# A change to a kernel

A Trainium2 kernel in raw Bass. Each change is traced through the code before it is run; then its result is given, and at the end why.

## The inputs

From the reference program:

~~~python
D_MODEL = 1024
BATCH = 1
SEQ = 256
DEPTH = 1
CHUNK = 64
EPS = 1e-6
GLA_HEADS = 4
GLA_DK = 64
GLA_DV = 128
GLA_GATE_RANK = 16
GLA_GATE_TAU = 16.0
GLA_GATE_BIAS_INIT = 2.0
ATT_HEADS = 8
ATT_DH = 64
N_BACK_CHUNKS = 8
BAND_CHUNKS = N_BACK_CHUNKS + 1
REL_CLIP = 256
MASK_VALUE = -1e30
N_EXPERTS = 32
TOP_K = 4
D_FF = D_MODEL
SWIGLU_ALPHA = 1.702
SWIGLU_LIMIT = 7.0
MOE_BLOCK = 256
GLA_QK_W = GLA_HEADS * GLA_DK
GLA_V_W = GLA_HEADS * GLA_DV
ATT_W = ATT_HEADS * ATT_DH
MIX_W = GLA_V_W + ATT_W
IN_SIZES = (GLA_QK_W, GLA_QK_W, GLA_V_W, GLA_GATE_RANK, GLA_V_W, ATT_W, ATT_W, ATT_W)
IN_W = sum(IN_SIZES)
IN_SPLITS = [int(s) for s in np.cumsum(IN_SIZES)[:-1]]
kernel_name = "hybrid_gla_bandattn_moe_block"
_drawn_inputs = setup_inputs
def setup_inputs(seed: int = 0) -> dict:
    key = jax.random.key(seed)
    ks = jax.random.split(key, 17)
    f32 = jnp.float32
    L, D = DEPTH, D_MODEL
    nrm = lambda k, shape, s: jax.random.normal(k, shape, f32) * s
    return {
        "x": nrm(ks[0], (BATCH, SEQ, D), 1.0),
        "norm1_g": 1.0 + nrm(ks[1], (L, D), 0.02),
        "w_in": nrm(ks[2], (L, D, IN_W), D ** -0.5),
        "gla_gate_up": nrm(ks[3], (L, GLA_GATE_RANK, GLA_QK_W), GLA_GATE_RANK ** -0.5),
        "gla_gate_bias": GLA_GATE_BIAS_INIT + nrm(ks[4], (L, GLA_QK_W), 0.1),
        "gla_norm_g": 1.0 + nrm(ks[5], (L, GLA_DV), 0.02),
        "q_norm_g": 1.0 + nrm(ks[6], (L, ATT_DH), 0.02),
        "k_norm_g": 1.0 + nrm(ks[7], (L, ATT_DH), 0.02),
        "rel_bias": nrm(ks[8], (L, ATT_HEADS, 2 * REL_CLIP + 1), 0.3),
        "w_out": nrm(ks[9], (L, MIX_W, D), MIX_W ** -0.5),
        "norm2_g": 1.0 + nrm(ks[10], (L, D), 0.02),
        "router_w": nrm(ks[11], (L, D, N_EXPERTS), D ** -0.5),
        "router_b": nrm(ks[12], (L, N_EXPERTS), 0.01),
        "moe_w_in": nrm(ks[13], (L, N_EXPERTS, D, 2 * D_FF), D ** -0.5),
        "moe_b_in": nrm(ks[14], (L, N_EXPERTS, 2 * D_FF), 0.01),
        "moe_w_out": nrm(ks[15], (L, N_EXPERTS, D_FF, D), D_FF ** -0.5),
        "moe_b_out": nrm(ks[16], (L, N_EXPERTS, D), 0.01),
    }
def setup_inputs(seed=0):
    import zlib
    import numpy as np
    out = dict(_drawn_inputs(seed))
    spreads = {}
    factors = {'q_norm_g': 3.012,
     'k_norm_g': 8.0,
     'moe_b_in': 8.0,
     'moe_b_out': 8.0,
     'gla_norm_g': 2.912,
     'router_b': 2.815}
    for name, (base, spread) in spreads.items():
        noise = np.random.default_rng([zlib.crc32(name.encode()), seed]).standard_normal(out[name].shape)
        drawn = base * np.exp(spread * noise) if base else spread * noise
        out[name] = __import__('jax').numpy.asarray(drawn.astype(out[name].dtype))
    for name, factor in factors.items():
        out[name] = (out[name] * factor).astype(out[name].dtype)
    return out
~~~

## The kernel

This version passes the check below. Parts that the changes do not touch are left out, as marked.

~~~python
from contextlib import ExitStack
import concourse.bass as bass
from concourse import mybir
P = 128
D = 1024
S = 256
T = S // P
CHUNK = 64
NCH = S // CHUNK
KD = D // P
EPS = 1e-6
GH, GDK, GDV, GRANK, GTAU = 4, 64, 128, 16, 16.0
AH, ADH = 8, 64
REL_CLIP = 256
MASK_VALUE = -1e30
NE, TOPK, F = 32, 4, 1024
ALPHA, LIMIT = 1.702, 7.0
GROUP = 512
UNITS = 4
SPLITS = 3
AQ, AK, AV, GQK, GV, OG = range(6)
GROUP_COL = (1552, 2064, 2576, 0, 512, 1040)
LR_COL = 1024
SLOTS = 64
ROUNDS = S // SLOTS
PAIRS = 2
EPI = 2 * PAIRS
ITERS = NE // EPI
SPARE_F = 2048
ROWS_IN, ROWS_OUT = 2, 4
CHUNK_F = ROWS_IN * 2 * F
RING = 8
IN_CHUNKS = 2 * KD // ROWS_IN
JOB_CHUNKS = IN_CHUNKS + 2 * KD // ROWS_OUT
ITER_CHUNKS = PAIRS * JOB_CHUNKS
EXTRA = 2
FIRST_EXTRA = RING - EXTRA
F32 = mybir.dt.float32
F32R = mybir.dt.float32r
BF16 = mybir.dt.bfloat16
I32 = mybir.dt.int32
U32 = mybir.dt.uint32
ALU = mybir.AluOpType
ACT = mybir.ActivationFunctionType
AX = mybir.AxisListType.X
def build(nc, x, norm1_g, w_in, gla_gate_up, gla_gate_bias, gla_norm_g, q_norm_g, k_norm_g,
          rel_bias, w_out, norm2_g, router_w, router_b, moe_w_in, moe_b_in, moe_w_out,
          moe_b_out, out):
    with ExitStack() as ctx:
        def sb(name, shape, dt=F32):
            return ctx.enter_context(nc.sbuf_tensor(name, shape, dt))
        def sem(name):
            return ctx.enter_context(nc.semaphore(name))
        with nc.sbuf_tensor("split_parts", [P, 5 * SPARE_F], F32R) as split_parts:
            parts = split_parts[:, :]
        ring = sb("ring", [P, RING, CHUNK_F])
        acc = sb("acc", [P, T, D])
        area = sb("area", [P, 15104])
# ... lines 59 to 61 left out
        before = sb("before", [P, P])
# ... lines 63 to 82 left out
        def part(base, off, *dims):
            n = 1
            for d in dims:
                n *= d
            v = base[:, off:off + n]
            if len(dims) == 1:
                return v
            names = "abc"[:len(dims)]
            return v.rearrange("p (%s) -> p %s" % (" ".join(names), " ".join(names)),
                               **{c: d for c, d in zip(names, dims)})
        def split_part(off, *dims):
            return part(parts, off, *dims)
# ... lines 95 to 126 left out
        w_buf = [part(spare, (12 + 2 * (g % 2)) * SPARE_F, KD, GROUP) for g in range(6)]
        w_out_sb = part(spare, 12 * SPARE_F, KD, D)
        extra = [part(area, at, CHUNK_F) for at in (0, 9216)]
        glu_c = part(area, 0, 2, GROUP)
        sig = part(area, 1024, 2, GROUP)
        lin_c = part(area, 2048, 2, GROUP)
        act_t = part(area, 3072, 2, GROUP)
# ... lines 134 to 139 left out
        actT = part(area, 9216, KD, P)
# ... lines 141 to 149 left out
        bank = [ctx.enter_context(nc.psum_tensor(f"bank{i}", [P, 512], F32)) for i in range(8)]
# ... lines 151 to 156 left out
        w_out_full = [sem(f"w_out_full{b}") for b in range(2)]
        extra_full = [sem(f"extra_full{i}") for i in range(EXTRA)]
        ring_full = [sem(f"ring_full{s}") for s in range(RING)]
        result_ready = sem("result_ready")
        pool_step, ident_ready, consts_ready, bias_split = map(sem, ("pool_step", "ident_ready", "consts_ready", "bias_split"))
        vec_step, act_step = sem("vec_step"), sem("act_step")
        sq1, root1, rstd1 = map(sem, ("sq1", "root1", "rstd1"))
# ... lines 164 to 190 left out
        gated_ready, bias_pick_ready = map(sem, ("gated_ready", "bias_pick_ready"))
        chunks_used, route_ready, pack_psum, pack_ready, hidden_psum = map(
            sem, ("chunks_used", "route_ready", "pack_psum", "pack_ready", "hidden_psum"))
        glu_clipped, lin_clipped, sig_ready, glu_ready, hidden_ready = map(
            sem, ("glu_clipped", "lin_clipped", "sig_ready", "glu_ready", "hidden_ready"))
        hiddenT_psum, hiddenT_ready, gatherT_psum, gatherT_ready = map(
            sem, ("hiddenT_psum", "hiddenT_ready", "gatherT_psum", "gatherT_ready"))
        y_psum, y_ready, comb_psum, comb_added = map(sem, ("y_psum", "y_ready", "comb_psum", "comb_added"))
        G1, G2, GN, GQ, GK, G2ROW = 0, KD, 2 * KD, 2 * KD + 1, 2 * KD + 2, 2 * KD + 3
        block = ctx.enter_context(nc.Block())
        def flag_column(quad, rnd):
            return (rnd - 1) * ITERS + quad
        def all_rounds(eng, run, no_more=None):
            run(0, 0, 0)
            with eng.Fori(1, ITERS) as it:
                run(it, it, 0)
            eng.wait_ge(flags_ready, 1)
            with eng.If(eng.value_load(flags[0:1, 24:25], min_val=0, max_val=1) != 0):
                done = eng.alloc_register("iterations_done")
                eng.reg_mov(done, ITERS)
                for rnd in range(1, ROUNDS):
                    with eng.Fori(0, ITERS) as quad:
                        col = eng.snap(quad + (rnd - 1) * ITERS)
                        flag = eng.value_load(flags[0:1, bass.ds(col, 1)], min_val=0, max_val=1)
                        with eng.If(flag != 0):
                            it = eng.snap(done, min_val=ITERS, max_val=ITERS * ROUNDS)
                            run(it, quad, rnd)
                            eng.reg_add(done, done, 1)
                        with eng.Else():
                            eng.nop()
                        eng.nop()
            with eng.Else():
                if no_more:
                    no_more()
                eng.nop()
            eng.nop()
        @block.sync
        def _(sp):
            for t in range(T):
                sp.dma_start(acc[:, t, :], x[0, t * P:(t + 1) * P, :]).then_inc(x_in[t], 16)
            def load_group(g):
                c = GROUP_COL[g]
                sp.dma_start(w_buf[g], w_in[0, :, c:c + GROUP].rearrange("(k p) n -> p k n", p=P))\
                    .then_inc(w_in_full[g], 16)
            def fill(buf, full, quad, c):
                job, r = divmod(c, JOB_CHUNKS)
                if r < IN_CHUNKS:
                    k, e = divmod(r, 2)
                    rows = slice(k * ROWS_IN * P, (k + 1) * ROWS_IN * P)
                    src = moe_w_in[0, bass.ds(quad * EPI + 2 * job + e, 1), rows, :]
                    src = src.rearrange("a (p b) f -> p a (b f)", b=ROWS_IN)
                else:
                    k, e = divmod(r - IN_CHUNKS, 2)
                    rows = slice(k * ROWS_OUT * P, (k + 1) * ROWS_OUT * P)
                    src = moe_w_out[0, bass.ds(quad * EPI + 2 * job + e, 1), rows, :]
                    src = src.rearrange("a (p b) d -> p a (b d)", b=ROWS_OUT)
                sp.dma_start(buf.rearrange("p (a f) -> p a f", a=1), src).then_inc(full, 16)
            def fill_ring(slot, quad, c):
                fill(ring[:, slot, :], ring_full[slot], quad, c)
            def fill_extra(i):
                fill(extra[i], extra_full[i], 0, FIRST_EXTRA + i)
            for i in range(4):
                c = GROUP_COL[0]
# ... lines 254 to 275 left out
            for i in range(3):
                rows = slice(32 * i, 32 * i + 32)
                sp.dma_start(b_in_raw[rows, :], moe_b_in[0]).then_inc(bias_in, 16)
                sp.dma_start(b_out_raw[rows, :], moe_b_out[0]).then_inc(bias_in, 16)
            def load_w_out(b):
                sp.dma_start(w_out_sb[:, 4 * b:4 * b + 4, :],
                             w_out[0, b * 512:(b + 1) * 512, :].rearrange("(k p) n -> p k n", p=P))\
                    .then_inc(w_out_full[b], 16)
# ... lines 284 to 303 left out
            sp.wait_ge(h2_ready, 2)
            fill_extra(1)
            def run(it, quad, rnd):
                first = isinstance(it, int)
                for c in range(RING if first else 0, ITER_CHUNKS):
                    if first and FIRST_EXTRA + RING <= c < 2 * RING:
                        continue
                    sp.wait_ge(chunks_used, it * ITER_CHUNKS + c - RING + 1)
                    fill_ring(c % RING, quad, c)
            def store(n):
                dh, t = divmod(n, 2)
                cols = slice(dh * GROUP, (dh + 1) * GROUP)
                sp.dma_start(out[0, t * P:(t + 1) * P, cols], acc[:, t, cols]).then_inc(out_stored, 16)
            def store_after_round_0():
                for n in range(4):
                    sp.wait_ge(comb_added, 4 * PAIRS * ITERS - 3 + n)
                    store(n)
            all_rounds(sp, run, store_after_round_0)
# ... lines 322 to 329 left out
        def _(pool):
            steps = [0]
            def step(ins):
                steps[0] += 1
                ins.then_inc(pool_step, 1)
                pool.wait_ge(pool_step, steps[0])
            step(pool.memset(ident[:, :], 0.0))
            step(pool.memset(eps[:, :], EPS))
            pool.affine_select(out=ident[:, :], in_=ident[:, :], compare_op=ALU.not_equal, fill=1.0,
                               base=0, pattern=[[-1, P]], channel_multiplier=1).then_inc(ident_ready, 1)
            pool.wait_ge(ident_ready, 1)
            step(pool.memset(ones[:, :], 1.0))
            step(pool.memset(lrT[0:32, :], 1.0))
# ... lines 343 to 360 left out
            step(pool.memset(expert_diff[96:128, :], -5.0))
            pool.memset(bias_parts[96:128, :], 0.0).then_inc(consts_ready, 1)
            pool.wait_ge(bias_in, 96)
            for n in range(3):
                parts_of = bias_parts[:, n * D:(n + 1) * D]
                raw = b_in_raw[:, n * D:(n + 1) * D] if n < 2 else b_out_raw
                step(pool.tensor_copy(parts_of[0:96, :], raw[0:96, :]))
                step(pool.tensor_tensor(bias_rest[0:96, :], raw[0:96, :], parts_of[0:96, :], ALU.subtract))
                step(pool.tensor_copy(parts_of[0:64, :], bias_rest[0:64, :]))
                ins = pool.tensor_tensor(parts_of[0:32, :], bias_rest[0:32, :], parts_of[0:32, :], ALU.subtract)
# ... lines 371 to 374 left out
        def _(act):
            act.dma_start(params[0:8, :], norm1_g[0].rearrange("(k p) -> k p", p=P)).then_inc(g1_in, 16)
            units = [0]
            def high_parts(count):
                for n in range(units[0], units[0] + count):
                    g, i = divmod(n, UNITS)
                    act.wait_ge(w_in_full[g] if g else w_first_full[i], 16)
                    if n >= SPLITS:
                        act.wait_ge(units_used, n - SPLITS + 1)
                    act.activation(w_high[n % SPLITS], w_buf[g][:, 2 * i:2 * i + 2, :], ACT.Copy)\
                        .then_inc(w_high_ready, 1)
                units[0] += count
            def hT_high_part(n):
                half, t = divmod(n, 2)
                act.wait_ge(hT_written, n + 1)
                act.activation(hT_high[:, 4 * half:4 * half + 4, t * P:(t + 1) * P],
                               hT[:, 4 * half:4 * half + 4, t * P:(t + 1) * P], ACT.Copy)\
                    .then_inc(hT_high_ready, 1)
# ... lines 393 to 405 left out
            act.wait_ge(sq1, 2)
            act.activation(stat[:, 2:4], stat[:, 0:2], ACT.Sqrt, bias=eps[:, 0:1], scale=1.0 / D).then_inc(root1, 1)
            high_parts(4)
            act.wait_ge(rstd1, 1)
            def project_out(g):
                act.wait_ge(units_used, UNITS * (g + 1))
                for t in range(T):
                    act.activation(proj[:, t, g * GROUP:(g + 1) * GROUP], bank[4 + 2 * (g % 2) + t][:, :],
                                   ACT.Copy, scale=stat[:, t:t + 1]).then_inc(proj_ready, 1)
            def squares(g):
                act.wait_ge(proj_ready, 2 * g + 2)
                if g:
                    act.wait_ge(qk_summed, 2 * g)
                for t in range(T):
                    act.activation(square[:, t * GROUP:(t + 1) * GROUP], proj[:, t, g * GROUP:(g + 1) * GROUP],
                                   ACT.Square).then_inc(qk_squared, 1)
                act.wait_ge(qk_summed, 2 * g + 2)
                act.activation(stat[:, 32 + 16 * g:48 + 16 * g], stat[:, 64 + 16 * g:80 + 16 * g], ACT.Sqrt,
                               bias=eps[:, 0:1], scale=1.0 / ADH).then_inc(qk_root, 1)
            project_out(AQ)
            squares(0)
# ... lines 427 to 451 left out
            def exps(t):
                act.wait_ge(max_ready, t + 1)
                for h in range(AH):
                    ins = act.activation(scores[t][:, h, :], scores[t][:, h, :], ACT.Exp,
                                         bias=stat[:, 8 + 8 * t + h:9 + 8 * t + h],
                                         accum_out=stat[:, 96 + 8 * t + h:97 + 8 * t + h])
                ins.then_inc(exp_ready, 1)
# ... lines 459 to 471 left out
            act.activation(decay_tok, bank[4][:, :].rearrange("p (t n) -> p t n", t=T), ACT.Exp,
                           scale=1.0 / GTAU).then_inc(rev_exp, 1)
            act.activation(stat[:, 24:32], bank[5][:, 0:8], ACT.Exp, scale=1.0 / GTAU).then_inc(rev_exp, 1)
            high_parts(1)
            exps(1)
# ... lines 477 to 482 left out
            act.wait_ge(bias_split, 1)
            act.activation(out_gate, proj[:, :, 5 * GROUP:6 * GROUP], ACT.Sigmoid).then_inc(gate_sig, 1)
            for n in range(4):
                act.wait_ge(probT_psum, n + 3)
# ... lines 487 to 500 left out
            for n in range(2):
                act.wait_ge(glaT_psum, n + 1)
                act.activation(mixT[:, 2 * n:2 * n + 2, :], bank[4 + n][:, :].rearrange("p (a b) -> p a b", a=2),
                               ACT.Copy, scale=gains[:, GN:GN + 1]).then_inc(glaT_ready, 1)
            for t in range(T):
                act.wait_ge(x1_ready, (2, 4)[t])
# ... lines 507 to 522 left out
            def run(it, quad, rnd):
                for a in range(PAIRS):
                    j = it * PAIRS + a
                    for hf in range(2):
                        act.wait_ge(glu_clipped, 2 * j + hf + 1)
                        act.activation(sig[:, hf, :], glu_c[:, hf, :], ACT.Sigmoid, scale=ALPHA)\
                            .then_inc(sig_ready, 1)
                    for hf in range(2):
                        act.wait_ge(hiddenT_psum, 2 * j + hf + 1)
                        act.activation(actT[:, 4 * hf:4 * hf + 4, :],
                                       bank[4 + hf][:, :].rearrange("p (a b) -> p a b", a=4), ACT.Copy)\
                            .then_inc(hiddenT_ready, 1)
                    act.wait_ge(gatherT_psum, j + 1)
                    act.activation(gatherT, bank[0][:, 0:S], ACT.Copy).then_inc(gatherT_ready, 1)
                    for dh in range(2):
                        act.wait_ge(y_psum, 2 * j + dh + 1)
                        act.activation(y_sb[:, dh, :], bank[6 + dh][:, :], ACT.Copy).then_inc(y_ready, 1)
            all_rounds(act, run)
        @block.vector
        def _(dve):
            steps = [0]
            def step(ins):
                steps[0] += 1
                ins.then_inc(vec_step, 1)
                dve.wait_ge(vec_step, steps[0])
# ... lines 548 to 551 left out
            def low_parts(count):
                for n in range(units[0], units[0] + count):
                    g, i = divmod(n, UNITS)
                    dve.wait_ge(w_high_ready, n + 1)
                    dve.tensor_tensor(w_low[n % SPLITS], w_buf[g][:, 2 * i:2 * i + 2, :], w_high[n % SPLITS],
                                      ALU.subtract)\
                        .then_inc(w_low_ready, 1)
                units[0] += count
            def hT_quarter(n):
                half, t = divmod(n, 2)
                dve.wait_ge(hT_psum, n + 1)
                g = gains[:, G1 + 4 * half:G1 + 4 * half + 4].unsqueeze(2)
                dve.tensor_tensor(hT[:, 4 * half:4 * half + 4, t * P:(t + 1) * P],
                                  bank[2 * t + half][:, :].rearrange("p (c s) -> p c s", c=4),
                                  g.to_broadcast([P, 4, P]), ALU.mult).then_inc(hT_written, 1)
            def hT_low_part(n):
                half, t = divmod(n, 2)
                dve.wait_ge(hT_high_ready, n + 1)
                at = slice(4 * half, 4 * half + 4), slice(t * P, (t + 1) * P)
                dve.tensor_tensor(hT_low[:, at[0], at[1]], hT[:, at[0], at[1]], hT_high[:, at[0], at[1]],
                                  ALU.subtract).then_inc(hT_low_ready, 1)
# ... lines 573 to 634 left out
            def scale_probs(t):
                dve.wait_ge(exp_ready, t + 1)
                r = stat[:, 96 + 8 * t:104 + 8 * t]
                step(dve.reciprocal(r, r))
                dve.tensor_tensor(scores[t], scores[t], r.unsqueeze(2).to_broadcast([P, AH, P * (t + 1)]), ALU.mult)\
                    .then_inc(prob_ready, 1)
# ... lines 641 to 687 left out
            def residual(t, dh):
                dve.wait_ge(mix_psum, 2 * t + dh + 1)
                v = acc[:, t, dh * GROUP:(dh + 1) * GROUP]
                dve.tensor_tensor(v, bank[(6, 7, 0, 1)[2 * t + dh]][:, :], v, ALU.add).then_inc(x1_ready, 1)
            def x1_turned(t):
                dve.wait_ge(x1T_psum, 2 * t + 2)
                dve.tensor_copy(x1T[:, 4:8, t * P:(t + 1) * P], bank[3 + 2 * t][:, :].rearrange("p (a b) -> p a b", a=4))\
                    .then_inc(x1T_dve, 1)
            def rms(t):
                dve.wait_ge(root2, t + 1)
                dve.reciprocal(stat[:, t:t + 1], stat[:, 2 + t:3 + t]).then_inc(rstd2, 1)
            def split_rest(t):
                dve.wait_ge(part0_ready, t + 1)
                dve.scalar_tensor_tensor(h2_rest, acc[:, t, :], stat[:, t:t + 1], h2_parts[0][:, t, :],
                                         ALU.mult, ALU.subtract).then_inc(rest_ready, 1)
            def split_last(t):
                dve.wait_ge(part1_ready, t + 1)
                dve.tensor_tensor(h2_parts[2][:, t, :], h2_rest, h2_parts[1][:, t, :], ALU.subtract)\
                    .then_inc(h2_ready, 1)
# ... lines 707 to 721 left out
            def pick_biases(a, quad):
                dve.tensor_scalar(bias_pick[a], expert_diff[:, :], pair_first[:, bass.ds(quad * PAIRS + a, 1)], None,
                                  ALU.is_equal).then_inc(bias_pick_ready, 1)
# ... lines 725 to 747 left out
            def find_rounds():
                step(dve.tensor_reduce(counts[0:1, 32:40], bank[5][0:1, 0:NE].rearrange("p (q e) -> p q e", e=EPI),
                                       AX, ALU.max))
                for r in range(1, ROUNDS):
                    dve.tensor_scalar(flags[0:1, flag_column(0, r):flag_column(0, r) + ITERS], counts[0:1, 32:40],
                                      float(SLOTS * r), None, ALU.is_gt)
                step(dve.tensor_reduce(counts[0:1, 40:41], counts[0:1, 32:40], AX, ALU.max))
                dve.tensor_scalar(flags[0:1, 24:25], counts[0:1, 40:41], float(SLOTS), None, ALU.is_gt)\
                    .then_inc(flags_ready, 1)
            def spread_gates():
# ... lines 758 to 769 left out
                step(ins)
            def route(j, a, quad, rnd, gated):
                for e in range(2):
                    for t in range(T):
                        n = quad * EPI + 2 * a + e
                        at = slot_of[:, t, rnd, bass.ds(n, 1)]
                        if gated:
                            ins = dve.tensor_scalar(pick_gated[a][:, t, e * SLOTS:(e + 1) * SLOTS], slot_iota[:, :],
                                                    at, gates[:, t, bass.ds(n, 1)], ALU.is_equal, ALU.mult)
                        else:
                            ins = dve.tensor_scalar(pick[a][:, t, e * SLOTS:(e + 1) * SLOTS], slot_iota[:, :],
                                                    at, None, ALU.is_equal)
                ins.then_inc(gated_ready if gated else route_ready, 1)
            def packed(j, a, halves=(0, 1)):
                for n in halves:
                    dve.wait_ge(pack_psum, 2 * j + n + 1)
                    g = gains[:, G2ROW + 4 * n:G2ROW + 4 * n + 4].unsqueeze(2)
                    dve.tensor_tensor(xeT[a][:, 4 * n:4 * n + 4, :], bank[6 + n][:, :].rearrange("p (c s) -> p c s", c=4),
                                      g.to_broadcast([P, 4, P]), ALU.mult).then_inc(pack_ready, 1)
            def hidden(j):
                for hf in range(2):
                    dve.wait_ge(hidden_psum, 4 * j + 2 * hf + 1)
                    dve.tensor_scalar(glu_c[:, hf, :], bank[hf][:, :], LIMIT, None, ALU.min).then_inc(glu_clipped, 1)
                    dve.wait_ge(hidden_psum, 4 * j + 2 * hf + 2)
                    dve.tensor_scalar(lin_c[:, hf, :], bank[2 + hf][:, :], LIMIT, -LIMIT, ALU.min, ALU.max)\
                        .then_inc(lin_clipped, 1)
                for hf in range(2):
                    dve.wait_ge(sig_ready, 2 * j + hf + 1)
                    dve.tensor_tensor(sig[:, hf, :], glu_c[:, hf, :], sig[:, hf, :], ALU.mult).then_inc(glu_ready, 1)
                    dve.wait_ge(glu_ready, 2 * j + hf + 1)
                    dve.scalar_tensor_tensor(act_t[:, hf, :], lin_c[:, hf, :], 1.0, sig[:, hf, :], ALU.add, ALU.mult)\
                        .then_inc(hidden_ready, 1)
            def combine(j):
                for n in range(4):
                    dh, t = divmod(n, 2)
                    dve.wait_ge(comb_psum, 3 * j + max(n, 1))
                    v = acc[:, t, dh * GROUP:(dh + 1) * GROUP]
                    dve.tensor_tensor(v, bank[4 + n][:, :], v, ALU.add).then_inc(comb_added, 1)
            def run(it, quad, rnd):
                j = it * PAIRS
                first = isinstance(it, int)
                if not first:
                    dve.wait_ge(comb_psum, 3 * j)
                    pick_biases(0, quad)
                route(j, 0, quad, rnd, False)
                if first:
                    packed(0, 0, (0,))
                    spread_gates()
                    find_rounds()
                pick_biases(1, quad)
                route(j + 1, 1, quad, rnd, False)
                route(j, 0, quad, rnd, True)
                route(j + 1, 1, quad, rnd, True)
                packed(j, 0, (1,) if first else (0, 1))
                hidden(j)
                packed(j + 1, 1)
                combine(j)
                hidden(j + 1)
                combine(j + 1)
# ... lines 829 to 831 left out
        def _(pe):
# ... lines 833 to 835 left out
            for half in range(2):
                for t in range(T):
# ... lines 838 to 841 left out
                    ins.then_inc(hT_psum, 1)
            def project(g, middle=None):
                if g >= 2:
                    pe.wait_ge(proj_ready, 2 * (g - 1))
# ... lines 846 to 876 left out
            def turn_low_rank():
                pe.wait_ge(low_rank_ready, 2)
                for t in range(T):
                    ins = pe.transpose(bank[1][0:GRANK, t * P:(t + 1) * P], low_rank[:, t, :], ident[:, :])
                ins.then_inc(lrT_psum, 1)
# ... lines 882 to 978 left out
            def mix(t, first_k, cols=(0, 1)):
                for dh in cols:
                    for k in range(first_k, first_k + 4):
                        ins = pe.matmul(bank[(6, 7, 0, 1)[2 * t + dh]][:, :], mixT[:, k, t * P:(t + 1) * P],
                                        w_out_sb[:, k, dh * GROUP:(dh + 1) * GROUP], start=(k == 4), stop=(k == 3))
                    if first_k == 0:
                        ins.then_inc(mix_psum, 1)
                    elif t == 1 and dh == 1:
                        ins.then_inc(att_mixed, 1)
            def turn_x1(t, half):
                pe.wait_ge(x1_ready, 2 * t + half + 1)
                for k in range(4 * half, 4 * half + 4):
                    ins = pe.transpose(bank[2 + 2 * t + half][:, (k % 4) * P:(k % 4 + 1) * P],
                                       acc[:, t, k * P:(k + 1) * P], ident[:, :])
                ins.then_inc(x1T_psum, 1)
            def logits(t):
                pe.wait_ge(x1T_act, t + 1)
                for k in range(KD):
                    if k == 4:
                        pe.wait_ge(x1T_dve, t + 1)
                    ins = pe.matmul(bank[6 + t][:, 0:NE], x1T[:, k, t * P:(t + 1) * P], w_router[:, k, :],
                                    start=(k == 0), stop=(k == KD - 1))
                ins.then_inc(logit_psum, 1)
# ... lines 1002 to 1029 left out
            pe.matmul(bank[4][:, NE:2 * NE], ones[:, :], mask[:, 0, :], start=True, stop=False)
            pe.matmul(bank[4][:, NE:2 * NE], before[:, :], mask[:, 1, :], start=False, stop=True).then_inc(rank_psum, 1)
            def pack(j, a, first, halves=(0, 1)):
                pe.wait_ge(route_ready, j + 1)
                if first:
                    pe.wait_ge(h2_ready, 2)
                elif a == 0:
                    pe.wait_ge(comb_added, 4 * j)
                for c in range(4 * halves[0], 4 * halves[-1] + 4):
                    rows, b = divmod(c, ROWS_IN)
                    cols = slice(rows * ROWS_IN * P + b, (rows + 1) * ROWS_IN * P, ROWS_IN)
                    for t in range(T):
                        for i in range(3):
                            ins = pe.matmul(bank[6 + c // 4][:, (c % 4) * P:(c % 4 + 1) * P],
                                            h2_parts[i][:, t, cols], pick[a][:, t, :],
                                            start=(t == 0 and i == 0), stop=(t == T - 1 and i == 2))
                            if a == 1 and c == 0 and t == 0 and i == 0:
                                ins.then_inc(chunks_used, 1)
                    if c % 4 == 3:
                        ins.then_inc(pack_psum, 1)
            def chunk(c, first):
                return extra[c - FIRST_EXTRA] if first and FIRST_EXTRA <= c < RING else ring[:, c % RING, :]
            def arrived(it, c, first):
                if first and FIRST_EXTRA <= c < RING:
                    pe.wait_ge(extra_full[c - FIRST_EXTRA], 16)
                    return
                fills = c // RING + (1 if c % RING < FIRST_EXTRA else 0)
                pe.wait_ge(ring_full[c % RING], it * (16 * (ITER_CHUNKS // RING)) + 16 * fills)
            def hidden_bias(j, a, first):
                pe.wait_ge(bias_pick_ready, j + 1)
                if first:
# ... lines 1061 to 1064 left out
                else:
                    pe.wait_ge(hidden_ready, 2 * j)
                    pe.wait_ge(gatherT_ready, j)
                for n in range(4):
                    pe.matmul(bank[n][:, :], bias_pick[a], bias_parts[:, n * GROUP:(n + 1) * GROUP],
                              start=True, stop=False, skip_group_check=True)
            def up(it, j, a, first):
                hidden_bias(j, a, first)
                if first:
                    pack(j, 0, True, (0,))
                for k in range(KD):
                    if first and k == KD // 2:
                        pack(j, 0, True, (1,))
                    if k % (KD // 2) == 0:
                        pe.wait_ge(pack_ready, 2 * j + 1 + 2 * k // KD)
                    rows, b = divmod(k, ROWS_IN)
                    c = a * JOB_CHUNKS + 2 * rows
                    if b == 0:
                        arrived(it, c, first)
                        arrived(it, c + 1, first)
                    for n in (0, 2, 1, 3):
                        for e in range(2):
                            f = b * 2 * F + n * GROUP
                            ins = pe.matmul(bank[n][64 * e:64 * e + 64, :], xeT[a][:, k, 64 * e:64 * e + 64],
                                            chunk(c + e, first)[:, f:f + GROUP],
                                            start=False, stop=(k == KD - 1), skip_group_check=True)
                            if b == ROWS_IN - 1 and n == 3 and (e == 0 or k < KD - 1):
                                ins.then_inc(chunks_used, 1)
                        if k == KD - 1:
                            ins.then_inc(hidden_psum, 1)
            def turn(j, a, first):
                if not first:
                    pe.wait_ge(comb_added, 4 * j)
                for hf in range(2):
                    pe.wait_ge(hidden_ready, 2 * j + hf + 1)
                    for i in range(4):
                        ins = pe.transpose(bank[4 + hf][:, i * P:(i + 1) * P], act_t[:, hf, i::ROWS_OUT], ident[:, :])
                        if a == 1 and hf == 0 and i == 0:
                            ins.then_inc(chunks_used, 1)
                    ins.then_inc(hiddenT_psum, 1)
                pe.wait_ge(gated_ready, j + 1)
                for t in range(T):
                    ins = pe.transpose(bank[0][:, t * P:(t + 1) * P], pick_gated[a][:, t, :], ident[:, :])
                ins.then_inc(gatherT_psum, 1)
            def down(it, j, a, first):
                pe.wait_ge(pack_ready, 2 * j + 4 if a == 0 else 2 * j + 2)
                pe.wait_ge(hiddenT_ready, 2 * j + 2)
                for dh in range(2):
                    c0 = 2 * D + dh * GROUP
                    pe.matmul(bank[6 + dh][:, :], bias_pick[a], bias_parts[:, c0:c0 + GROUP],
                              start=True, stop=False, skip_group_check=True)
                for k in range(KD):
                    rows, b = divmod(k, ROWS_OUT)
                    c = a * JOB_CHUNKS + IN_CHUNKS + 2 * rows
                    if b == 0:
                        arrived(it, c, False)
                        arrived(it, c + 1, False)
                    for dh in range(2):
                        for e in range(2):
                            f = b * D + dh * GROUP
                            ins = pe.matmul(bank[6 + dh][64 * e:64 * e + 64, :], actT[:, k, 64 * e:64 * e + 64],
                                            ring[:, (c + e) % RING, f:f + GROUP], start=False, stop=(k == KD - 1),
                                            skip_group_check=True)
                            if b == ROWS_OUT - 1 and dh == 1 and (e == 0 or k < KD - 1):
                                ins.then_inc(chunks_used, 1)
                        if k == KD - 1:
                            ins.then_inc(y_psum, 1)
            def spread(j):
                pe.wait_ge(gatherT_ready, j + 1)
                for n in range(4):
                    dh, t = divmod(n, 2)
                    pe.wait_ge(y_ready, 2 * j + 1 + dh)
                    ins = pe.matmul(bank[4 + n][:, :], gatherT[:, t * P:(t + 1) * P], y_sb[:, dh, :],
                                    start=True, stop=True)
                    ins.then_inc(comb_psum if n else chunks_used, 1)
            def run(it, quad, rnd):
                first = isinstance(it, int)
                j = it * PAIRS
                if not first:
                    pack(j, 0, False)
                up(it, j, 0, first)
                pack(j + 1, 1, False)
                turn(j, 0, first)
                down(it, j, 0, first)
                spread(j)
                up(it, j + 1, 1, False)
                turn(j + 1, 1, False)
                down(it, j + 1, 1, False)
                spread(j + 1)
            all_rounds(pe, run)
_INS = ['x', 'norm1_g', 'w_in', 'gla_gate_up', 'gla_gate_bias', 'gla_norm_g', 'q_norm_g', 'k_norm_g',
        'rel_bias', 'w_out', 'norm2_g', 'router_w', 'router_b', 'moe_w_in', 'moe_b_in', 'moe_w_out', 'moe_b_out']
_OUTS = [((1, S, D), 'float32')]
def kernel(**inputs):
# ... lines 1159 to 1164 left out
    for name in _INS:
        a = _np.ascontiguousarray(inputs[name])
        arrays[f"in_{name}_dram"] = a
        args.append(nc.dram_tensor(f"in_{name}_dram", a.shape, _mybir.dt.from_np(a.dtype), kind="ExternalInput").ap())
    for i, (shape, dtype) in enumerate(_OUTS):
        dt = _mybir.dt.from_np(_np.dtype(dtype))
        args.append(nc.dram_tensor(f"out_{i}_dram", shape, dt, kind="ExternalOutput").ap())
# ... lines 1172 to 1175 left out
~~~

## The check

Each version is built for the chip and then run in the instruction-level simulator with its race detector on. The run must end, and the outputs must be finite and agree with the reference within bounds. A version can fail by a data race, a semaphore race, a deadlock, NaN or inf, wrong values, a read of memory that it has not written, or a refusal by the build. The simulator fills memory that was never written with NaN and refuses most reads of bytes that still belong to an earlier tile.

## Change 1, to the kernel above

~~~diff
--- before.py
+++ after.py
@@ -1,3 +1,4 @@
+import math
 from contextlib import ExitStack
 import concourse.bass as bass
 from concourse import mybir
@@ -15,6 +16,7 @@
 MASK_VALUE = -1e30
 NE, TOPK, F = 32, 4, 1024
 ALPHA, LIMIT = 1.702, 7.0
+SIG_LIMIT = 1.0 / (1.0 + math.exp(-ALPHA * LIMIT))
 GROUP = 512
 UNITS = 4
 SPLITS = 3
@@ -34,6 +36,7 @@
 JOB_CHUNKS = IN_CHUNKS + 2 * KD // ROWS_OUT
 ITER_CHUNKS = PAIRS * JOB_CHUNKS
 EXTRA = 2
+HALVED = (JOB_CHUNKS + IN_CHUNKS - 2, JOB_CHUNKS + IN_CHUNKS - 1, 2 * JOB_CHUNKS - 2, 2 * JOB_CHUNKS - 1)
 FIRST_EXTRA = RING - EXTRA
 F32 = mybir.dt.float32
 F32R = mybir.dt.float32r
@@ -127,7 +130,6 @@
         w_buf = [part(spare, (12 + 2 * (g % 2)) * SPARE_F, KD, GROUP) for g in range(6)]
         w_out_sb = part(spare, 12 * SPARE_F, KD, D)
         extra = [part(area, at, CHUNK_F) for at in (0, 9216)]
-        glu_c = part(area, 0, 2, GROUP)
         sig = part(area, 1024, 2, GROUP)
         lin_c = part(area, 2048, 2, GROUP)
         act_t = part(area, 3072, 2, GROUP)
@@ -157,6 +159,7 @@
         w_out_full = [sem(f"w_out_full{b}") for b in range(2)]
         extra_full = [sem(f"extra_full{i}") for i in range(EXTRA)]
         ring_full = [sem(f"ring_full{s}") for s in range(RING)]
+        half_full = {c: sem(f"half_full{c}") for c in HALVED}
         result_ready = sem("result_ready")
         pool_step, ident_ready, consts_ready, bias_split = map(sem, ("pool_step", "ident_ready", "consts_ready", "bias_split"))
         vec_step, act_step = sem("vec_step"), sem("act_step")
@@ -191,19 +194,22 @@
         gated_ready, bias_pick_ready = map(sem, ("gated_ready", "bias_pick_ready"))
         chunks_used, route_ready, pack_psum, pack_ready, hidden_psum = map(
             sem, ("chunks_used", "route_ready", "pack_psum", "pack_ready", "hidden_psum"))
-        glu_clipped, lin_clipped, sig_ready, glu_ready, hidden_ready = map(
-            sem, ("glu_clipped", "lin_clipped", "sig_ready", "glu_ready", "hidden_ready"))
+        lin_clipped, sig_ready, gate_ready, hidden_ready = map(
+            sem, ("lin_clipped", "sig_ready", "gate_ready", "hidden_ready"))
         hiddenT_psum, hiddenT_ready, gatherT_psum, gatherT_ready = map(
             sem, ("hiddenT_psum", "hiddenT_ready", "gatherT_psum", "gatherT_ready"))
         y_psum, y_ready, comb_psum, comb_added = map(sem, ("y_psum", "y_ready", "comb_psum", "comb_added"))
         G1, G2, GN, GQ, GK, G2ROW = 0, KD, 2 * KD, 2 * KD + 1, 2 * KD + 2, 2 * KD + 3
         block = ctx.enter_context(nc.Block())
+        def static(it, n):
+            return isinstance(it, int) and it == n
         def flag_column(quad, rnd):
             return (rnd - 1) * ITERS + quad
         def all_rounds(eng, run, no_more=None):
             run(0, 0, 0)
-            with eng.Fori(1, ITERS) as it:
+            with eng.Fori(1, ITERS - 1) as it:
                 run(it, it, 0)
+            run(ITERS - 1, ITERS - 1, 0)
             eng.wait_ge(flags_ready, 1)
             with eng.If(eng.value_load(flags[0:1, 24:25], min_val=0, max_val=1) != 0):
                 done = eng.alloc_register("iterations_done")
@@ -232,7 +238,7 @@
                 c = GROUP_COL[g]
                 sp.dma_start(w_buf[g], w_in[0, :, c:c + GROUP].rearrange("(k p) n -> p k n", p=P))\
                     .then_inc(w_in_full[g], 16)
-            def fill(buf, full, quad, c):
+            def fill(buf, full, quad, c, half=None):
                 job, r = divmod(c, JOB_CHUNKS)
                 if r < IN_CHUNKS:
                     k, e = divmod(r, 2)
@@ -244,9 +250,14 @@
                     rows = slice(k * ROWS_OUT * P, (k + 1) * ROWS_OUT * P)
                     src = moe_w_out[0, bass.ds(quad * EPI + 2 * job + e, 1), rows, :]
                     src = src.rearrange("a (p b) d -> p a (b d)", b=ROWS_OUT)
+                if half is not None:
+                    cols = slice(half * CHUNK_F // 2, (half + 1) * CHUNK_F // 2)
+                    buf, src = buf[:, cols], src[:, :, cols]
                 sp.dma_start(buf.rearrange("p (a f) -> p a f", a=1), src).then_inc(full, 16)
             def fill_ring(slot, quad, c):
                 fill(ring[:, slot, :], ring_full[slot], quad, c)
+            def fill_half(slot, quad, c, half):
+                fill(ring[:, slot, :], ring_full[slot] if half else half_full[c], quad, c, half)
             def fill_extra(i):
                 fill(extra[i], extra_full[i], 0, FIRST_EXTRA + i)
             for i in range(4):
@@ -304,9 +315,16 @@
             sp.wait_ge(h2_ready, 2)
             fill_extra(1)
             def run(it, quad, rnd):
-                first = isinstance(it, int)
+                first = static(it, 0)
                 for c in range(RING if first else 0, ITER_CHUNKS):
                     if first and FIRST_EXTRA + RING <= c < 2 * RING:
+                        continue
+                    if static(it, ITERS - 1) and c in HALVED:
+                        if c % 2 == 0:
+                            sp.wait_ge(chunks_used, it * ITER_CHUNKS + c - RING + 2)
+                            for half in range(2):
+                                fill_half(c % RING, quad, c, half)
+                                fill_half((c + 1) % RING, quad, c + 1, half)
                         continue
                     sp.wait_ge(chunks_used, it * ITER_CHUNKS + c - RING + 1)
                     fill_ring(c % RING, quad, c)
@@ -364,6 +382,8 @@
             for n in range(3):
                 parts_of = bias_parts[:, n * D:(n + 1) * D]
                 raw = b_in_raw[:, n * D:(n + 1) * D] if n < 2 else b_out_raw
+                if n == 1:
+                    step(pool.tensor_scalar(raw[0:96, :], raw[0:96, :], 1.0, None, ALU.add))
                 step(pool.tensor_copy(parts_of[0:96, :], raw[0:96, :]))
                 step(pool.tensor_tensor(bias_rest[0:96, :], raw[0:96, :], parts_of[0:96, :], ALU.subtract))
                 step(pool.tensor_copy(parts_of[0:64, :], bias_rest[0:64, :]))
@@ -524,8 +544,8 @@
                 for a in range(PAIRS):
                     j = it * PAIRS + a
                     for hf in range(2):
-                        act.wait_ge(glu_clipped, 2 * j + hf + 1)
-                        act.activation(sig[:, hf, :], glu_c[:, hf, :], ACT.Sigmoid, scale=ALPHA)\
+                        act.wait_ge(hidden_psum, 4 * j + 2 * hf + 1)
+                        act.activation(sig[:, hf, :], bank[hf][:, :], ACT.Sigmoid, scale=ALPHA)\
                             .then_inc(sig_ready, 1)
                     for hf in range(2):
                         act.wait_ge(hiddenT_psum, 2 * j + hf + 1)
@@ -788,16 +808,15 @@
                                       g.to_broadcast([P, 4, P]), ALU.mult).then_inc(pack_ready, 1)
             def hidden(j):
                 for hf in range(2):
-                    dve.wait_ge(hidden_psum, 4 * j + 2 * hf + 1)
-                    dve.tensor_scalar(glu_c[:, hf, :], bank[hf][:, :], LIMIT, None, ALU.min).then_inc(glu_clipped, 1)
                     dve.wait_ge(hidden_psum, 4 * j + 2 * hf + 2)
-                    dve.tensor_scalar(lin_c[:, hf, :], bank[2 + hf][:, :], LIMIT, -LIMIT, ALU.min, ALU.max)\
+                    dve.tensor_scalar(lin_c[:, hf, :], bank[2 + hf][:, :], 1.0 - LIMIT, 1.0 + LIMIT, ALU.max, ALU.min)\
                         .then_inc(lin_clipped, 1)
-                for hf in range(2):
                     dve.wait_ge(sig_ready, 2 * j + hf + 1)
-                    dve.tensor_tensor(sig[:, hf, :], glu_c[:, hf, :], sig[:, hf, :], ALU.mult).then_inc(glu_ready, 1)
-                    dve.wait_ge(glu_ready, 2 * j + hf + 1)
-                    dve.scalar_tensor_tensor(act_t[:, hf, :], lin_c[:, hf, :], 1.0, sig[:, hf, :], ALU.add, ALU.mult)\
+                    dve.wait_ge(lin_clipped, 2 * j + hf + 1)
+                    dve.scalar_tensor_tensor(sig[:, hf, :], sig[:, hf, :], SIG_LIMIT, lin_c[:, hf, :], ALU.min, ALU.mult)\
+                        .then_inc(gate_ready, 1)
+                    dve.wait_ge(gate_ready, 2 * j + hf + 1)
+                    dve.scalar_tensor_tensor(act_t[:, hf, :], bank[hf][:, :], LIMIT, sig[:, hf, :], ALU.min, ALU.mult)\
                         .then_inc(hidden_ready, 1)
             def combine(j):
                 for n in range(4):
@@ -807,7 +826,7 @@
                     dve.tensor_tensor(v, bank[4 + n][:, :], v, ALU.add).then_inc(comb_added, 1)
             def run(it, quad, rnd):
                 j = it * PAIRS
-                first = isinstance(it, int)
+                first = static(it, 0)
                 if not first:
                     dve.wait_ge(comb_psum, 3 * j)
                     pick_biases(0, quad)
@@ -1049,6 +1068,11 @@
                         ins.then_inc(pack_psum, 1)
             def chunk(c, first):
                 return extra[c - FIRST_EXTRA] if first and FIRST_EXTRA <= c < RING else ring[:, c % RING, :]
+            def half_arrived(it, c):
+                if static(it, ITERS - 1) and c in HALVED:
+                    pe.wait_ge(half_full[c], 16)
+                else:
+                    arrived(it, c, static(it, 0))
             def arrived(it, c, first):
                 if first and FIRST_EXTRA <= c < RING:
                     pe.wait_ge(extra_full[c - FIRST_EXTRA], 16)
@@ -1079,9 +1103,11 @@
                         pe.wait_ge(pack_ready, 2 * j + 1 + 2 * k // KD)
                     rows, b = divmod(k, ROWS_IN)
                     c = a * JOB_CHUNKS + 2 * rows
-                    if b == 0:
-                        arrived(it, c, first)
-                        arrived(it, c + 1, first)
+                    for e in range(2):
+                        if b == 0:
+                            half_arrived(it, c + e)
+                        elif static(it, ITERS - 1) and c in HALVED:
+                            arrived(it, c + e, False)
                     for n in (0, 2, 1, 3):
                         for e in range(2):
                             f = b * 2 * F + n * GROUP
@@ -1106,29 +1132,43 @@
                 for t in range(T):
                     ins = pe.transpose(bank[0][:, t * P:(t + 1) * P], pick_gated[a][:, t, :], ident[:, :])
                 ins.then_inc(gatherT_psum, 1)
-            def down(it, j, a, first):
+            def out_bias(j, a):
                 pe.wait_ge(pack_ready, 2 * j + 4 if a == 0 else 2 * j + 2)
-                pe.wait_ge(hiddenT_ready, 2 * j + 2)
                 for dh in range(2):
                     c0 = 2 * D + dh * GROUP
                     pe.matmul(bank[6 + dh][:, :], bias_pick[a], bias_parts[:, c0:c0 + GROUP],
                               start=True, stop=False, skip_group_check=True)
-                for k in range(KD):
+            def down(it, j, a, first):
+                def slice_of(k, dh):
                     rows, b = divmod(k, ROWS_OUT)
                     c = a * JOB_CHUNKS + IN_CHUNKS + 2 * rows
-                    if b == 0:
-                        arrived(it, c, False)
-                        arrived(it, c + 1, False)
-                    for dh in range(2):
+                    for e in range(2):
+                        f = b * D + dh * GROUP
+                        ins = pe.matmul(bank[6 + dh][64 * e:64 * e + 64, :], actT[:, k, 64 * e:64 * e + 64],
+                                        ring[:, (c + e) % RING, f:f + GROUP], start=False, stop=(k == KD - 1),
+                                        skip_group_check=True)
+                        if b == ROWS_OUT - 1 and dh == 1 and (e == 0 or k < KD - 1):
+                            ins.then_inc(chunks_used, 1)
+                    if k == KD - 1:
+                        ins.then_inc(y_psum, 1)
+                for rows in range(2):
+                    c = a * JOB_CHUNKS + IN_CHUNKS + 2 * rows
+                    pe.wait_ge(hiddenT_ready, 2 * j + 1 + rows)
+                    for e in range(2):
+                        half_arrived(it, c + e)
+                    for b in range(2):
+                        for dh in range(2):
+                            slice_of(ROWS_OUT * rows + b, dh)
+                    if static(it, ITERS - 1) and c in HALVED:
                         for e in range(2):
-                            f = b * D + dh * GROUP
-                            ins = pe.matmul(bank[6 + dh][64 * e:64 * e + 64, :], actT[:, k, 64 * e:64 * e + 64],
-                                            ring[:, (c + e) % RING, f:f + GROUP], start=False, stop=(k == KD - 1),
-                                            skip_group_check=True)
-                            if b == ROWS_OUT - 1 and dh == 1 and (e == 0 or k < KD - 1):
-                                ins.then_inc(chunks_used, 1)
-                        if k == KD - 1:
-                            ins.then_inc(y_psum, 1)
+                            arrived(it, c + e, False)
+                        for dh in range(2):
+                            for b in range(2, 4):
+                                slice_of(ROWS_OUT * rows + b, dh)
+                    else:
+                        for b in range(2, 4):
+                            for dh in range(2):
+                                slice_of(ROWS_OUT * rows + b, dh)
             def spread(j):
                 pe.wait_ge(gatherT_ready, j + 1)
                 for n in range(4):
@@ -1138,16 +1178,18 @@
                                     start=True, stop=True)
                     ins.then_inc(comb_psum if n else chunks_used, 1)
             def run(it, quad, rnd):
-                first = isinstance(it, int)
+                first = static(it, 0)
                 j = it * PAIRS
                 if not first:
                     pack(j, 0, False)
                 up(it, j, 0, first)
                 pack(j + 1, 1, False)
                 turn(j, 0, first)
+                out_bias(j, 0)
                 down(it, j, 0, first)
                 spread(j)
                 up(it, j + 1, 1, False)
+                out_bias(j + 1, 1)
                 turn(j + 1, 1, False)
                 down(it, j + 1, 1, False)
                 spread(j + 1)
~~~

### Trace

1. Hunks in order.
 - `SIG_LIMIT` and `HALVED` are added.
 - `glu_c` (area 0..1023) goes, four `half_full` semaphores come, and `glu_clipped`/`glu_ready` become `gate_ready`.
 - `static` is added, and `all_rounds` peels `run(ITERS - 1, ...)`.
 - `fill` gains `half`, and SP splits the `HALVED` chunks.
 - Pool adds 1.0 to columns D..2D of `b_in_raw`.
 - ACT takes the sigmoid from `bank[hf]`.
 - DVE `hidden` is rewritten over `lin_c`, `sig`, `act_t` and banks 0..3.
 - `up` waits per half.
 - `down` loses its bias matmuls to `out_bias`, has its loop regrouped and waits on `hiddenT_ready` by half.
 - PE `run` places `out_bias(j, 0)` after `turn`, but `out_bias(j + 1, 1)` before `turn`.

2. Constants. JOB_CHUNKS = 8 + 4 = 12 and ITER_CHUNKS = 24, so HALVED = (18, 19, 22, 23), ring slots 2, 3, 6, 7. ITERS = 8: static 0, dynamic 1..6, static 7. Does anything still treat integer 7 as first? SP, DVE and PE all use `static(it, 0)`, and ACT's `run` has no `first`. This is consistent.

3. Split fills, it = 7, c = 18. SP waits for `chunks_used` at 168 + 18 - 8 + 2 = 180, which frees chunks 10 and 11, the former holders of slots 2 and 3. Half 0 increments `half_full[18]`, and half 1 increments `ring_full[2]`. PE's `arrived` wants 7*48 + 16*(2 + 1) = 384, which is 8 iterations of 3 fills. Each slot's ring semaphore still gets one 16 per chunk. Half 0 is columns 0..2047: b = 0 of an input chunk, or b = 0,1 of an output chunk. `up` waits `half_full` at b = 0 and `ring_full` at b = 1, and `down` waits `ring_full` before b = 2,3. Covered.

4. `chunks_used` in the regrouped `down`. The increment stays at b = 3, dh = 1, and in the halved order (dh outer) that is still the last slice of the chunk pair. For k = 7 `y_psum` is incremented at dh 0, then dh 1. The totals do not move.

5. Arithmetic. Is the new gate equal to the old one? Banks 2,3 are columns 1024..2047, and the Pool hunk at n = 1 adds 1 to exactly those biases. Clipping lin+1 to [-6, 8] equals clip(lin, -7, 7) + 1. Sigmoid is monotone, so min(sigmoid(αg), `SIG_LIMIT`) equals sigmoid(α·min(g, 7)). DVE then multiplies by min(g, 7). Values agree. The in-place Pool add follows `bias_in` >= 96 (six DMAs of 16) and goes through `step`, so the following copy is held by its wait.

6. Does earlier writing of `act_t` hit `extra[0]` (area 0..4095) in job 0? Chunk 6 is read at `f = b * 2 * F + n * GROUP`. The k = 7 reads in order are n=0: 2048..2559, n=2: 3072..3583, n=1: 2560..3071, n=3: 3584..4095. After `hidden_psum` 2, DVE writes `lin_c` hf 0 at 2048..2559 and later `act_t` hf 0 at 3072..3583, both already read. `sig` at 1024..2047 belongs to k = 6. The hf 1 writes of `lin_c` and `act_t` wait for `hidden_psum` 4. The Trainium skill's TensorE page says matmuls start and complete in program order, so those counts cover the earlier reads.

7. Banks 0..3. ACT reads bank 0 after count 1 while DVE reads bank 2 after count 2: separate banks. DVE reads bank 0 only behind `sig_ready` and `gate_ready`. For the next job, `hidden_bias` waits `hidden_ready` 2j, and `turn` writes bank 0 after both `hidden_ready` increments. Each `scalar_tensor_tensor` has at most one PSUM input. `sig` for the next job is written after `hidden_psum` of that job, which lies behind `hidden_ready`. Closed.

8. Banks 6 and 7 around `out_bias`. Writers: `pack`, `out_bias`, `down`, and `spread` through `bank[4 + n]` with n = 2,3. Reader of the spread result: DVE `combine(j)`, `dve.tensor_tensor(v, bank[4 + n][:, :], v, ALU.add)`, signalled by `comb_added`.
 For a = 0, j = 2: `turn(j, 0, first)` waits `comb_added` 4*2 = 8 before `out_bias(2, 0)`. Ordered.
 For a = 1, same iteration, PE issues `spread(2)`, `up(it, 3, 1, False)`, `out_bias(3, 1)`, then `turn(3, 1, False)`. The wait `pe.wait_ge(comb_added, 4 * j)` = 12 sits in `turn`, after the bias matmuls. In the former order it came before `down` and its bias matmuls.

9. Does some other wait imply that `combine(2)` has read banks 6 and 7? DVE order is `hidden(j)`, `packed(j + 1, 1)`, `combine(j)`, `hidden(j + 1)`.
 - `out_bias(3, 1)` waits `pack_ready` 2*3 + 2 = 8, delivered by `packed(3, 1)`, which precedes `combine(2)`.
 - `hidden_bias` in `up` waits `hidden_ready` 6, which is `hidden(2)`, also earlier; `gatherT_ready` 3 comes from ACT's copy of bank 0.
 - `bias_pick_ready` 4 comes from `pick_biases` near the start of DVE's run.
 - Ring waits lead to SP, which waits on `chunks_used`, incremented by PE only.
 - ACT's run waits on `hidden_psum`, `hiddenT_psum`, `gatherT_psum` and `y_psum`; none carries `combine(2)`.
 - `spread(2)` waits `y_ready`, before `combine(2)` reads banks 6 and 7.
 No path remains. The start=True bias matmuls write banks 6 and 7 on all 128 partitions with nothing ordering them after the DVE reads of the combined output.

10. Does it occur in the static first iteration? Job 1: `spread(0)` fills banks 4..7, `up(0, 1, 1, False)` waits `hidden_ready` 2, `out_bias(1, 1)` waits `pack_ready` 4, and `comb_added` 4 is awaited only in `turn(1, ...)`. The same gap exists, and no left-out line intervenes, since the non-first branch of `hidden_bias` is printed. The 128 expert matmuls of `up` usually give DVE time to finish, but that is timing, not a wait. The PSUM page of the Trainium skill also makes a TensorE write against a VectorE read in one bank and quadrant a collision.

11. Liveness: DVE's hf loop needs only `hidden_psum` and `sig_ready`, and ACT needs only `hidden_psum`; `out_bias` waits on `pack_ready`, which DVE issues without needing `turn(j + 1)`. No cycle appears.

12. Weighing: values, counts, split fills and area reuse hold. The fault is the moved `out_bias(j + 1, 1)`: an unordered PE write against the `combine(j)` reads of banks 6 and 7, present from the first iteration. The forecast is a data race reported by the detector, even when the numbers would come out right.

Verdict before the run: it fails with a data race (chance of passing: 5 in 100).

### Result

The version failed with a data race.

~~~text
PsumBankConflict: PSUM bank conflict (core 0): PE WRITE(bank6) and the earlier DVE READ(bank6) both use PSUM bank 6, partitions 0-31, and nothing orders them: the earlier instruction is DVE instruction #168 and engine PE is only synchronized with DVE instructions through #165.
Prior Instruction I-2110 : DVE TensorTensor wait:S[comb_psum]>=2 out=[dt.float32@acc_set+512:[[2048, 128], [1, 512]]] in=[dt.float32@bank6_set:[[512, 128], [1, 512]], dt.float32@acc_set+512:[[2048, 128], [1, 512]]] op=AluOpType.add  update:S[comb_added]++1
Current Instruction I-4089 :  PE Matmult wait:S[pack_ready]>=4 out=[dt.float32@bank6_set:[[512, 128], [1, 512]]] in=[dt.bfloat16@bias_parts_set+2048:[[3072, 128], [1, 512]], dt.bfloat16@area_set+28928:[[30208, 128], [1, 128]]] start_tensor_calc=True stop_tensor_calc=False tile_size=(128, 128) tile_position=(0, 0) 
~~~

## Trying a fix

Steps 8 to 10 found it: I-4089 is `out_bias(1, 1)`, behind `pack_ready` 4, and I-2110 is the first add of `combine(0)`, DVE #168, beyond PE's #165. `out_bias` needs `comb_added` 4*j for a = 1; a wait there keeps its early place.

~~~diff
--- before.py
+++ after.py
@@ -1134,4 +1134,6 @@
                 ins.then_inc(gatherT_psum, 1)
             def out_bias(j, a):
+                if a == 1:
+                    pe.wait_ge(comb_added, 4 * j)
                 pe.wait_ge(pack_ready, 2 * j + 4 if a == 0 else 2 * j + 2)
                 for dh in range(2):
~~~

For job 1 the wait is for `comb_added` 4, so all four adds of `combine(0)` are over before either bias matmul writes. Those adds need only `comb_psum` from `spread(0)`, already issued, and precede `hidden(1)` on DVE, so no cycle appears. For a = 0 `turn` still waits first. No count changes. The remaining risk is a second fault later in the halved fills or peeled iteration, which steps 3 and 4 make unlikely. Chance of passing: 88 in 100.

The patched version passed the check.

The run confirms that the added wait orders the bias matmuls after `combine(j)`; the patched version was not run on a chip. The patch cures the fault, giving up only their overlap with those adds. In the cause, "the first add of `combine(0)`" is false: bank 6 belongs to n = 2, the third. In the forecast, "For a = 0 `turn` still waits first" fails for job 0, which has no earlier combine.

## Why change 1 failed

The deciding rule is in the message: a TensorE write and an earlier VectorE access of one bank and quadrant that nothing orders are a PSUM bank conflict. By the Trainium skill's PSUM page the two at once collide, without arbitration. Before the change the bias matmuls stood in `down`, after `turn`'s wait. A chip is exposed whenever the two overlap or PE comes first; the matmuls of `up` give only time, and how often it would strike is not run.

The trace in hindsight. The forecast was right, and by the real cause: steps 8 to 10 found the wait left behind in `turn` and ruled out the other waits. Step 10 is false in "The 128 expert matmuls of `up`": 8 values of k, 4 of n and 2 of e make 64. The verdict does not rest on that number. The pass of the patched version bears out, for the simulator, steps 3 to 7 and 11 on split fills, arithmetic, area reuse, banks 0 to 3 and liveness, since the patch adds only the wait. Step 3's count of 8 iterations of 3 fills takes the first fill of slot 2 from left-out lines, since SP's `run` starts at chunk 8 in the first iteration. The deciding steps 8 to 10 rest on printed lines; the non-first branch of `hidden_bias` is among them.

To carry over. When a PSUM write is hoisted above another helper on the same engine, list the waits inside that helper and check that each reader of the bank's previous contents is still awaited before the write. Check too whether the semaphore that remains is incremented before or after that reader.
